# A change to a kernel

A Trainium2 kernel in Tile for eight cores. Each change is traced through the code before it is run; then its result is given, and at the end why.

## The inputs

From the reference program:

~~~python
D_MODEL = 1024
BATCH = 1
SEQ = 1024
DEPTH = 1
GRID_W = 64
CTX_LEN = 256
CHUNK = 128
Q_BLOCK = 128
EPS = 1e-6
ROPE_THETA = 10000.0
N_MOD = 6
A_HEADS = 4
A_HEAD_DIM = 64
A_WIDTH = A_HEADS * A_HEAD_DIM
ATT_Q_HEADS = 8
ATT_KV_HEADS = 2
ATT_HEAD_DIM = 64
ATT_REP = ATT_Q_HEADS // ATT_KV_HEADS
ATT_WIDTH = ATT_Q_HEADS * ATT_HEAD_DIM
ATT_KV_WIDTH = ATT_KV_HEADS * ATT_HEAD_DIM
ATT_SCALE = ATT_HEAD_DIM ** -0.5
ROPE_AXIS_DIM = ATT_HEAD_DIM // 2
ROPE_AXIS_FREQS = ROPE_AXIS_DIM // 2
C_WIDTH = 256
D_MIX = A_WIDTH + ATT_WIDTH + C_WIDTH
D_FF = 2816
OFF_AU = 0
OFF_AV = OFF_AU + A_WIDTH
OFF_Q = OFF_AV + A_WIDTH
OFF_K = OFF_Q + ATT_WIDTH
OFF_V = OFF_K + ATT_KV_WIDTH
OFF_CB = OFF_V + ATT_KV_WIDTH
OFF_CC = OFF_CB + C_WIDTH
OFF_CH = OFF_CC + C_WIDTH
D_IN = OFF_CH + C_WIDTH
kernel_name = "hybrid_parallel_heads_diffusion_trunk"
_first_inputs = setup_float32
~~~

The reference program's inputs, by name, type and shape, before any split over the cores:

~~~text
x: bfloat16 [1, 1024, 1024]
c: bfloat16 [1, 1024]
ctx: bfloat16 [1, 256, 1024]
c_ctx: bfloat16 [1024]
w_mod: bfloat16 [1, 1024, 6144]
b_mod: bfloat16 [1, 6144]
norm1_g: bfloat16 [1, 1024]
w_in: bfloat16 [1, 1024, 2048]
q_norm_g: bfloat16 [1, 64]
k_norm_g: bfloat16 [1, 64]
gmlp_w: bfloat16 [1, 4, 128, 128]
gmlp_b: bfloat16 [1, 4, 128]
conv_c_w: bfloat16 [1, 3, 256]
w_out: bfloat16 [1, 1024, 1024]
norm2_g: bfloat16 [1, 1024]
ffn_up: bfloat16 [1, 1024, 5632]
ffn_conv_w: bfloat16 [1, 3, 5632]
ffn_down: bfloat16 [1, 2816, 1024]
final_g: bfloat16 [1024]
~~~

## The kernel

This version passes the check below.

~~~python
import numpy as np
import ml_dtypes
from contextlib import ExitStack
from concourse import mybir, bass
from concourse.libnrt import PhysicalAddress, get_dma_mask_from_physical, logical_to_physical_core_id
BF = mybir.dt.bfloat16
F32 = mybir.dt.float32
ALU = mybir.AluOpType
AF = mybir.ActivationFunctionType
AX = mybir.AxisListType
PSUM = bass.MemoryType.PSUM
G8 = [list(range(8))]
EPS = 1e-6
DEPTH = 3
def input_shard_spec():
    return {}
def _tables():
    t = np.arange(1024)
    row, col = (t // 64).astype(np.float64), (t % 64).astype(np.float64)
    inv = 10000.0 ** (-2.0 * np.arange(16) / 32.0)
    ang = np.stack([row[:, None] * inv, col[:, None] * inv], axis=1)
    c, s = np.cos(ang), np.sin(ang)
    cf = np.stack([c, c], axis=2).reshape(1024, 64)
    sf = np.stack([-s, s], axis=2).reshape(1024, 64)
    return np.concatenate([cf, sf], axis=1).astype(np.float32)
def _masks():
    m = np.zeros((8, 18), np.float32)
    for r in range(8):
        if r > 0:
            m[r, r - 1] = 1.0
            m[r, 16] = 1.0
        if r < 7:
            m[r, 8 + r + 1] = 1.0
            m[r, 17] = 1.0
    return m
def kernel(tc, ins, outs):
    nc = tc.nc
    out = outs[0]
    pe, dve, act, pool, sp = nc.tensor, nc.vector, nc.scalar, nc.gpsimd, nc.sync
    rope_d = nc.inline_tensor(_tables(), name="rope_tab")
    mask_d = nc.inline_tensor(_masks(), name="halo_mask")
    id_d = nc.inline_tensor(np.eye(128).astype(ml_dtypes.bfloat16), name="ident_tab")
    sel = np.zeros((4, 2, 128), np.float32)
    for t in range(2):
        for p in range(128):
            sel[2 * t + p // 64, t, p] = 1.0
    sel_d = nc.inline_tensor(sel.astype(ml_dtypes.bfloat16), name="sel_tab")
    x_d = ins["x"][0]
    ctx_d = ins["ctx"][0]
    w_mod = ins["w_mod"][0]
    b_mod = ins["b_mod"][0]
    w_in = ins["w_in"][0]
    w_out = ins["w_out"][0]
    f_up = ins["ffn_up"][0]
    f_dn = ins["ffn_down"][0]
    f_cw = ins["ffn_conv_w"][0]
    pid = nc.partition_id()
    SYNC = mybir.DependencyInfo(mybir.DependencyClass.Sync, mybir.DependencyReason.DATA)
    def after(a, b):
        tc.add_manual_dep(a.ins, b.ins.name, SYNC, reason="order")
    es = ExitStack()
    with es:
        es.enter_context(tc.manual_schedule())
        wp = es.enter_context(tc.sbuf_pool(name="wp", bufs=1))
        cp = es.enter_context(tc.sbuf_pool(name="cp", bufs=1))
        er_cm = tc.sbuf_pool(name="er", bufs=1)
        er = er_cm.__enter__()
        ps1 = tc.tile_pool(name="ps1", bufs=1, space=PSUM)
        p1 = ps1.__enter__()
        win = wp.tile([128, 8, 2048], BF, name="win", offset=0)
        wm1 = wp.tile([128, 8, 256], BF, name="wm1", offset=32768)
        wm2 = wp.tile([128, 8, 512], BF, name="wm2", offset=36864)
        wout = wp.tile([128, 8, 1024], BF, name="wout", offset=45056)
        cx = [wp.tile([128, 1024], BF, name=f"cx{t}", offset=135168 + 2048 * t) for t in range(2)]
        cv = er.tile([128, 2, 8], BF, name="cv")
        xt = cp.tile([128, 1024], BF, name="xt")
        ident = cp.tile([128, 128], BF, name="ident")
        stream = []
        def wload(dst, src, hold=None):
            d = sp.dma_start(dst, src)
            if len(stream) >= DEPTH:
                after(d, stream[-DEPTH])
            if hold is not None:
                after(d, hold)
            stream.append(d)
        sp.dma_start(cx[0][:], ctx_d[0:128, :])
        act.preload_act_table_set("natural_log_exp_and_others")
        sp.dma_start(xt[:], x_d[bass.ds(pid * 128, 128), :])
        act.dma_start(ident[:], id_d[:, :])
        r1 = er.tile([10, 128], BF, name="r1")
        act.dma_start(r1[0:8, :], ins["norm1_g"][0].rearrange("(t p) -> t p", p=128))
        act.dma_start(r1[8:10, :], b_mod[bass.ds(pid * 256, 256)].rearrange("(t p) -> t p", p=128))
        wload(wm1[:], w_mod[:, bass.ds(pid * 256, 256)].rearrange("(p j) n -> p j n", p=128))
        win_v = w_in.rearrange("(k p) n -> p k n", p=128)
        wload(win[:, :, 1024:1280], win_v[:, :, 1024:1280])
        pool.dma_start(cv[:, 0, :], ins["c"][0].rearrange("(p j) -> p j", p=128))
        pool.dma_start(cv[:, 1, :], ins["c_ctx"].rearrange("(p j) -> p j", p=128))
        qg = cp.tile([128, 2, 64], BF, name="qg")
        pool.dma_start(qg[:, 0, :], ins["q_norm_g"][0:1, :].partition_broadcast(128))
        pool.dma_start(qg[:, 1, :], ins["k_norm_g"][0:1, :].partition_broadcast(128))
        rope = er.tile([128, 128], F32, name="rope")
        pool.dma_start(rope[:], rope_d[bass.ds(pid * 128, 128), :])
        mk = cp.tile([128, 18], F32, name="mk")
        pool.dma_start(mk[:], mask_d[bass.ds(pid, 1), :].partition_broadcast(128))
        r2 = er.tile([18, 128], BF, name="r2")
        pool.dma_start(r2[0:4, :], b_mod[bass.ds(pid * 512 + 2048, 512)].rearrange("(t p) -> t p", p=128))
        pool.dma_start(r2[4:12, :], ins["norm2_g"][0].rearrange("(t p) -> t p", p=128))
        pool.dma_start(r2[12:18, :], ins["conv_c_w"][0].rearrange("w (t p) -> (w t) p", p=128))
        ones = cp.tile([128, 128], BF, name="ones")
        dve.memset(ones[:], 1.0)
        wz = cp.tile([128, 512], BF, name="wz")
        dve.memset(wz[:], 0.0)
        epsb = cp.tile([128, 1], F32, name="epsb")
        dve.memset(epsb[:], EPS)
        wps = p1.tile([128, 512], F32, name="wps")
        def warm(n, rhs=None):
            for _ in range(n):
                pe.matmul(wps[:], lhsT=ones[:], rhs=wz[:] if rhs is None else rhs, start=True, stop=True)
        def rsq(dst, src):
            act.activation(dst, src, AF.Ln, bias=epsb[0:src.shape[0], :])
            return act.activation(dst, dst, AF.Exp, scale=-0.5)
        th = er.tile([128, 2, 8], F32, name="th")
        dve.tensor_scalar(th[:], cv[:], -1.0, 80.0, ALU.mult, ALU.min)
        ssq = cp.tile([128, 4], F32, name="ssq")
        rs = cp.tile([128, 4], F32, name="rs")
        junk = cp.tile([128, 1024], BF, name="junk")
        sc = cp.tile([128, 2, 8], BF, name="sc")
        act.activation(junk[:], cx[0][:], AF.Square, scale=1.0 / 32, accum_out=ssq[:, 2:3])
        rsq(rs[:, 2:3], ssq[:, 2:3])
        act.activation(th[:], th[:], AF.Exp)
        dve.tensor_scalar(th[:], th[:], 1.0, None, ALU.add)
        dve.reciprocal(th[:], th[:])
        dve.tensor_tensor(sc[:], th[:], cv[:], ALU.mult)
        act.activation(junk[:], xt[:], AF.Square, scale=1.0 / 32, accum_out=ssq[:, 0:1])
        rsq(rs[:, 0:1], ssq[:, 0:1])
        warm(4, xt[:, 0:512])
        r1t = cp.tile([128, 10], F32, name="r1t")
        g1n, bm1 = r1t[:, 0:8], r1t[:, 8:10]
        xn = wp.tile([128, 1024], BF, name="xn", offset=129536)
        cxn = [wp.tile([128, 1024], BF, name=f"cxn{t}", offset=139264 + 2048 * t) for t in range(2)]
        hT = er.tile([128, 8, 130], BF, name="hT")
        hcT = wp.tile([128, 8, 256], BF, name="hcT", offset=147456)
        xT = cp.tile([128, 8, 128], BF, name="xT")
        xnT = er.tile([128, 8, 128], BF, name="xnT")
        cxT = wp.tile([128, 8, 256], BF, name="cxT", offset=143360)
        def trans8(src, dsts, engs):
            for half in range(2):
                tp = p1.tile([128, 4, 128], BF, name="tp", tag="tp", bufs=4)
                for k in range(4):
                    kk = half * 4 + k
                    pe.transpose(tp[:, k, :], src[:, kk * 128:(kk + 1) * 128], ident[:])
                (act.copy if engs[half] else dve.tensor_copy)(dsts(half), tp[:])
        dve.tensor_scalar(cxn[0][:], cx[0][:], rs[:, 2:3], None, ALU.mult)
        r1p = p1.tile([128, 10], BF, name="r1p", tag="tp", bufs=4)
        pe.transpose(r1p[:], r1[:], ident[0:10, 0:10])
        dve.tensor_copy(r1t[:], r1p[:])
        gm = p1.tile([128, 2, 2], F32, name="gm", tag="pj", bufs=3)
        for t in range(2):
            for j in range(8):
                pe.matmul(gm[:, t, :], lhsT=wm1[:, j, t * 128:(t + 1) * 128], rhs=sc[:, :, j], start=(j == 0), stop=(j == 7))
        m1 = cp.tile([128, 2, 2], F32, name="m1")
        M1 = cp.tile([128, 8, 2, 2], F32, name="M1")
        m1i = dve.tensor_tensor(m1[:], gm[:], bm1.unsqueeze(2).to_broadcast([128, 2, 2]), ALU.add)
        with tc.collective(replica_groups=G8, shared_outs=[M1[:]], sems=1) as cc:
            inc = cc.remote_dma_broadcast_einops(M1[:], m1[:], remote_sem=cc.sems[0], repeat="R p t v -> S p R t v")
            cc.wait_inc(cc.sems[0], inc, acquire=[M1[:]])
        KV = cp.tile([128, 8, 272], BF, name="KV")
        ccm = tc.collective(replica_groups=G8, shared_outs=[KV[:]], sems=1)
        cc = ccm.__enter__()
        dve.tensor_scalar(xn[:], xt[:], rs[:, 0:1], None, ALU.mult)
        warm(2)
        win_q = win[:, :, 512:1024]
        wload(cx[1][:], ctx_d[128:256, :], hold=m1i)
        for k in range(2):
            wload(win[:, k * 4:k * 4 + 4, 512:1024], win_v[:, k * 4:k * 4 + 4, 512:1024])
        wload(win[:, :, 256:512], win_v[:, :, 256:512])
        r3 = er.tile([44, 3, 128], BF, name="r3")
        pool.dma_start(r3[:], f_cw.rearrange("w (t p) -> t w p", p=128))
        trans8(xn, lambda h: xnT[:, h * 4:h * 4 + 4, :], (0, 0))
        cxp = []
        for half in range(2):
            tp = p1.tile([128, 4, 128], BF, name="tp", tag="tp", bufs=4)
            for k in range(4):
                kk = half * 4 + k
                pe.transpose(tp[:, k, :], cxn[0][:, kk * 128:(kk + 1) * 128], ident[:])
            cxp.append(tp)
        warm(1)
        M1v = M1[:].rearrange("p r t v -> p (r t) v")
        A1 = cp.tile([128, 8, 2], F32, name="A1")
        dve.scalar_tensor_tensor(A1[:], M1v[:, 8:16, :], 1.0, g1n.unsqueeze(2).to_broadcast([128, 8, 2]), ALU.add, ALU.mult)
        def modul(dst, src, k, v, on_act):
            if on_act:
                act.activation(dst, src, AF.Identity, scale=A1[:, k, v:v + 1], bias=M1v[:, k, v:v + 1])
            else:
                dve.tensor_scalar(dst, src, A1[:, k, v:v + 1], M1v[:, k, v:v + 1], ALU.mult, ALU.add)
        for k in range(8):
            modul(hT[:, k, 1:129], xnT[:, k, :], k, 0, k % 3 == 1)
        act.copy(cxT[:, 0:4, 0:128], cxp[0][:])
        rc = er.tile([128, 2, 2, 64], F32, name="rc")
        def rope_tab(i):
            s_ = 0.125 if i == 0 else 1.0
            dve.scalar_tensor_tensor(rc[:, i, 0, :], rope[:, 0:64], s_, qg[:, i, :], ALU.mult, ALU.mult)
            gsw = qg[:, i, :].rearrange("p (a h f) -> p a h f", a=2, h=2)
            osw = rc[:, i, 1, :].rearrange("p (a h f) -> p a h f", a=2, h=2)
            rsw = rope[:, 64:128].rearrange("p (a h f) -> p a h f", a=2, h=2)
            for hh in range(2):
                dve.scalar_tensor_tensor(osw[:, :, hh, :], rsw[:, :, hh, :], s_, gsw[:, :, 1 - hh, :], ALU.mult, ALU.mult)
        rope_tab(1)
        dve.tensor_copy(cxT[:, 4:8, 0:128], cxp[1][:])
        kv = p1.tile([128, 256], F32, name="kv", tag="pj", bufs=3)
        for k in range(8):
            pe.matmul(kv[:], lhsT=hT[:, k, 1:129], rhs=win[:, k, 1024:1280], start=(k == 0), stop=(k == 7))
        kvs = cp.tile([128, 272], BF, name="kvs")
        for e in range(2):
            pool.tensor_copy(kvs[:, 256 + 8 * e:264 + 8 * e], hT[:, :, 1 + 127 * e])
        def rope_pre(e, dst, src, b_, nh, i):
            av_ = dst.rearrange("p (h d) -> p h d", d=64)
            s3 = src.rearrange("p (h d) -> p h d", d=64)
            e.tensor_tensor(av_, s3, rc[:, i, 0, :].unsqueeze(1).to_broadcast([128, nh, 64]), ALU.mult)
            s5 = src.rearrange("p (h a t f) -> p h a t f", a=2, t=2, f=16)
            b5 = b_.rearrange("p (h a t f) -> p h a t f", a=2, t=2, f=16)
            r4 = rc[:, i, 1, :].rearrange("p (a t f) -> p a t f", a=2, t=2)
            for t in range(2):
                e.tensor_tensor(b5[:, :, :, t, :], s5[:, :, :, 1 - t, :],
                                r4[:, :, t, :].unsqueeze(1).to_broadcast([128, nh, 2, 16]), ALU.mult)
            return e.tensor_tensor(dst, dst, b_, ALU.add)
        s1 = er.tile([128, 16], F32, name="s1")
        kvf = er.tile([128, 256], F32, name="kvf")
        act.copy(kvf[:], kv[:])
        for g in range(2):
            act.activation(junk[:, g * 64:g * 64 + 64], kvf[:, g * 64:g * 64 + 64], AF.Square, scale=0.125, accum_out=s1[:, 12 + g:13 + g])
        pool.tensor_copy(kvs[:, 128:256], kvf[:, 128:256])
        xtp = []
        for half in range(2):
            tp = p1.tile([128, 4, 128], BF, name="tp", tag="tp", bufs=4)
            for k in range(4):
                kk = half * 4 + k
                pe.transpose(tp[:, k, :], xt[:, kk * 128:(kk + 1) * 128], ident[:])
            xtp.append(tp)
        kn = er.tile([128, 128], F32, name="kn")
        kr = er.tile([128, 128], BF, name="kr")
        rb = er.tile([128, 512], F32, name="rb")
        rope_pre(dve, kn[:], kvf[:, 0:128], rb[:, 0:128], 2, 1)
        rsq(s1[:, 12:14], s1[:, 12:14])
        act.activation(junk[:], cx[1][:], AF.Square, scale=1.0 / 32, accum_out=ssq[:, 3:4])
        rsq(rs[:, 3:4], ssq[:, 3:4])
        dve.tensor_tensor(kr[:].rearrange("p (h d) -> p h d", d=64), kn[:].rearrange("p (h d) -> p h d", d=64),
                          s1[:, 12:14].unsqueeze(2).to_broadcast([128, 2, 64]), ALU.mult)
        warm(7)
        tk = p1.tile([128, 128], BF, name="tk", tag="tp", bufs=4)
        pe.transpose(tk[:], kr[:], ident[:])
        rp = p1.tile([128, 150], BF, name="rp", tag="tp", bufs=4)
        r2p, r3p = rp[:, 0:18], rp[:, 18:150].rearrange("p (w t) -> p w t", w=3)
        pe.transpose(r2p, r2[:], ident[0:18, 0:18])
        for w in range(3):
            pe.transpose(r3p[:, w, :], r3[:, w, :], ident[0:44, 0:44])
        kvi = dve.tensor_copy(kvs[:, 0:128], tk[:])
        rope_tab(0)
        dve.tensor_copy(xT[:, 4:8, :], xtp[1][:])
        dve.tensor_scalar(cxn[1][:], cx[1][:], rs[:, 3:4], None, ALU.mult)
        fg = cp.tile([128, 1024], BF, name="fg")
        inc = cc.remote_dma_broadcast_einops(KV[:], kvs[:], remote_sem=cc.sems[0], repeat="R p f -> S p R f")
        cc.wait_inc(cc.sems[0], inc, acquire=[KV[:]])
        ccm.__exit__(None, None, None)
        gbr = cp.tile([4, 128], BF, name="gbr")
        pool.dma_start(gbr[:], ins["gmlp_b"][0])
        selt = cp.tile([4, 2, 128], BF, name="selt")
        pool.dma_start(selt[:], sel_d[:, :, :])
        wcb = wp.tile([128, 8, 256], BF, name="wcb", offset=32768)
        for c in (0, 1536, 1792):
            wload(win[:, :, c:c + 256], win_v[:, :, c:c + 256], hold=kvi if c == 0 else None)
        wm2_v = w_mod[:, bass.ds(pid * 512 + 2048, 512)].rearrange("(p j) n -> p j n", p=128)
        for h in range(2):
            wload(wm2[:, h * 4:h * 4 + 4, :], wm2_v[:, h * 4:h * 4 + 4, :])
        wload(wcb[:], win_v[:, :, 1280:1536])
        wout_v = w_out.rearrange("(k p) n -> p k n", p=128)
        for h in range(4):
            wload(wout[:, h * 2:h * 2 + 2, :], wout_v[:, h * 2:h * 2 + 2, :])
        up_v = f_up.rearrange("(k p) (a n) -> p k a n", p=128, a=2)
        dn_v = f_dn.rearrange("(i p) n -> p i n", p=128)
        wup, wdn = [], []
        def load_up(i, hold=None):
            t = wp.tile([128, 8, 2, 256], BF, name=f"wup{i}", offset=45056 + 16384 + i * 8192)
            for a in (1, 0):
                wload(t[:, :, a, :], up_v[:, :, a, i * 256:(i + 1) * 256], hold=hold if a == 1 else None)
            wup.append(t)
        def load_dn(i):
            t = wp.tile([128, 2, 1024], BF, name=f"wdn{i}", offset=i * 4096)
            wload(t[:], dn_v[:, 2 * i:2 * i + 2, :])
            wdn.append(t)
        def halo(dst, src, tmp, red):
            for s in range(2):
                dve.tensor_tensor(tmp[:, s, :, :], src(s), mk[:, s * 8:(s + 1) * 8].unsqueeze(1).to_broadcast([128, 8, 8]), ALU.mult)
            dve.tensor_reduce(red, tmp, AX.X, ALU.add)
            dve.tensor_copy(dst[:, :, 0], red[:, 0, :])
            dve.tensor_copy(dst[:, :, 129], red[:, 1, :])
        ht_ = cp.tile([128, 2, 8, 8], F32, name="ht_")
        hr_ = cp.tile([128, 2, 8], F32, name="hr_")
        qf = er.tile([128, 512], F32, name="qf")
        qn = wp.tile([128, 512], F32, name="qn", offset=133120)
        qr = er.tile([128, 512], BF, name="qr")
        sq = er.tile([128, 512], F32, name="sq")
        qp = p1.tile([128, 512], F32, name="qp", tag="pj", bufs=3)
        def q_proj(ks):
            for k in ks:
                pe.matmul(qp[:].rearrange("p (j g d) -> p j g d", g=2, d=64), lhsT=hT[:, k, 1:129],
                          rhs=win_q[:, k, :].rearrange("p (g j d) -> p j g d", g=2, d=64), start=(k == 0), stop=(k == 7))
        act.copy(xT[:, 0:4, :], xtp[0][:])
        r2t = cp.tile([128, 18], F32, name="r2t")
        act.copy(r2t[:], r2p)
        bm2, g2n = r2t[:, 0:4], r2t[:, 4:12]
        ccw = r2t[:, 12:18].rearrange("p (w t) -> p w t", w=3)
        fcwf = cp.tile([128, 3, 44], F32, name="fcwf")
        act.copy(fcwf[:], r3p)
        q_proj(range(4))
        trans8(cxn[1], lambda h: cxT[:, h * 4:h * 4 + 4, 128:256], (0, 1))
        q_proj(range(4, 8))
        modul(hcT[:, 5, :], cxT[:, 5, :], 5, 1, True)
        for k in (0, 1, 2, 3, 4, 6, 7):
            modul(hcT[:, k, :], cxT[:, k, :], k, 1, False)
        for h in range(2):
            act.copy(qf[:, h * 256:h * 256 + 256], qp[:, h * 256:h * 256 + 256])
        act.activation(sq[:], qf[:], AF.Square, scale=0.125)
        rope_pre(pool, qn[:, 0:256], qf[:, 0:256], rb[:, 0:256], 4, 0)
        rope_pre(pool, qn[:, 256:512], qf[:, 256:512], rb[:, 256:512], 4, 0)
        gw = er.tile([128, 4, 128], BF, name="gw")
        pool.dma_start(gw[:], ins["gmlp_w"][0].rearrange("h p q -> p h q"))
        kvc = [p1.tile([128, 256], F32, name=f"kvc{t}", tag="pj", bufs=3) for t in range(2)]
        for k in range(8):
            for t in range(2):
                pe.matmul(kvc[t][:, 0:128], lhsT=hcT[:, k, t * 128:(t + 1) * 128], rhs=win[:, k, 1024:1152], start=(k == 0), stop=(k == 7))
        for t in range(2):
            for k in range(8):
                pe.matmul(wps[:, t * 128:(t + 1) * 128], lhsT=hcT[:, k, t * 128:(t + 1) * 128], rhs=win[:, k, 1152:1280], start=(k == 0), stop=(k == 7))
        QT = [cp.tile([128, 2, 128], BF, name=f"QT{i}") for i in range(2)]
        def q_norm(e, h):
            e.tensor_tensor(qr[:, h * 256:h * 256 + 256].rearrange("p (h d) -> p h d", d=64),
                            qn[:, h * 256:h * 256 + 256].rearrange("p (h d) -> p h d", d=64),
                            s1[:, h * 4:h * 4 + 4].unsqueeze(2).to_broadcast([128, 4, 64]), ALU.mult)
        def q_trans(tq, h):
            for j in range(2):
                pe.transpose(tq[:, j, :], qr[:, h * 256 + j * 128:h * 256 + j * 128 + 128], ident[:])
        KcT = cp.tile([128, 256], BF, name="KcT")
        Vc = cp.tile([128, 2, 128], BF, name="Vc")
        kcb = er.tile([128, 2, 2, 64], BF, name="kcb")
        kg = er.tile([128, 4, 64], F32, name="kg")
        mixT = cp.tile([128, 8, 128], BF, name="mixT")
        wsT = cp.tile([128, 4, 128], BF, name="wsT")
        def projT(dsts, c0, n):
            for t, d in enumerate(dsts):
                if d is None:
                    continue
                for k in range(8):
                    pe.matmul(d, lhsT=win[:, k, c0 + t * 128:c0 + (t + 1) * 128],
                              rhs=hT[:, k, 0:130] if n == 130 else hT[:, k, 1:129], start=(k == 0), stop=(k == 7))
        gg = er.tile([128, 512], F32, name="gg")
        sqc = er.tile([128, 4, 64], F32, name="sqc")
        dve.tensor_reduce(s1[:, 0:8], sq[:].rearrange("p (h d) -> p h d", d=64), AX.X, ALU.add)
        for t in range(2):
            act.activation(sqc[:, 2 * t:2 * t + 2, :], kvc[t][:, 0:128].rearrange("p (h d) -> p h d", d=64), AF.Square, scale=0.125)
        rsq(s1[:, 0:8], s1[:, 0:8])
        dve.tensor_reduce(s1[:, 8:12], sqc[:], AX.X, ALU.add)
        for t in range(2):
            dve.tensor_tensor(kg[:, 2 * t:2 * t + 2, :], kvc[t][:, 0:128].rearrange("p (h d) -> p h d", d=64),
                              qg[:, 1, :].unsqueeze(1).to_broadcast([128, 2, 64]), ALU.mult)
        rsq(s1[:, 8:12], s1[:, 8:12])
        act.copy(Vc[:], wps[:, 0:256].rearrange("p (t n) -> p t n", t=2))
        act.preload_act_table_set("gelu_apprx_tanh_and_others")
        avu = p1.tile([128, 512], F32, name="avu", tag="pj", bufs=3)
        for k in range(8):
            pe.matmul(avu[:, 0:256], lhsT=hT[:, k, 1:129], rhs=win[:, k, 256:512], start=(k == 0), stop=(k == 7))
        q_norm(dve, 0)
        q_norm(pool, 1)
        tk2 = p1.tile([128, 2, 128], BF, name="tk2", tag="tp", bufs=4)
        tq0 = p1.tile([128, 2, 128], BF, name="tq", tag="tp", bufs=4)
        q_trans(tq0, 0)
        dve.tensor_tensor(kcb[:].rearrange("p t g d -> p (t g) d"), kg[:], s1[:, 8:12].unsqueeze(2).to_broadcast([128, 4, 64]), ALU.mult)
        dve.tensor_copy(QT[0][:], tq0[:])
        def au_proj(t, ks):
            for k in ks:
                pe.matmul(avu[:, 256 + 128 * t:384 + 128 * t], lhsT=win[:, k, t * 128:(t + 1) * 128], rhs=hT[:, k, 1:129], start=(k == 0), stop=(k == 7))
        au_proj(0, range(4))
        for t in range(2):
            pe.transpose(tk2[:, t, :], kcb[:, t, :, :], ident[:])
        au_proj(0, range(4, 8))
        au_proj(1, range(8))
        dve.tensor_copy(KcT[:], tk2[:].rearrange("p t n -> p (t n)"))
        halo(hT[:], lambda s: KV[:, :, 264 - 8 * s:272 - 8 * s].rearrange("p r k -> p k r"), ht_[:], hr_[:])
        act.activation(gg[:], avu[:], AF.Gelu_apprx_tanh)
        act.preload_act_table_set("natural_log_exp_and_others")
        m2 = cp.tile([128, 4], F32, name="m2")
        M2 = cp.tile([128, 8, 4], F32, name="M2")
        M2v = M2[:].rearrange("p r t -> p (r t)")
        G1 = M2v[:, 0:8]
        B2 = M2v[:, 8:16]
        A2 = cp.tile([128, 8], F32, name="A2")
        g2r = xt[:].rearrange("p (f n) -> p f n", f=8)
        ps1.__exit__(None, None, None)
        for i in range(4):
            load_up(i)
            load_dn(i)
        ps2 = tc.tile_pool(name="ps2", bufs=1, space=PSUM, reuse_waits="tile")
        p2 = ps2.__enter__()
        SS = [p2.tile([128, 1536], F32, name=f"S{i}", offset=6144 * i) for i in range(2)]
        TT = [p2.tile([128, 512], F32, name=f"T{i}", offset=12288 + 2048 * i) for i in range(2)]
        Sb = [SS[i][:, 0:1280] for i in range(2)]
        pt0 = TT[0][:, 0:256].bitcast(BF).rearrange("p (t n) -> p t n", n=128)
        pt1 = TT[1][:, 0:384].bitcast(BF).rearrange("p (t n) -> p t n", n=128)
        Oa = TT[0][:, 256:512].rearrange("p (j g d) -> p j g d", g=2, d=64)
        Ob2 = TT[1][:, 384:512].rearrange("p (g d) -> p g d", d=64)
        Op = [Oa[:, 0, :, :], Oa[:, 1, :, :], Ob2, Oa[:, 0, :, :]]
        Pb = [wp.tile([128, 1280], BF, name=f"P{i}", offset=126976 + i * 2560) for i in range(2)]
        PTb = [wp.tile([128, 10, 128], BF, name=f"PT{i}", offset=135168 + i * 2560) for i in range(2)]
        sums = cp.tile([128, 8], F32, name="sums")
        nmx = cp.tile([128, 8], F32, name="nmx")
        rin = cp.tile([128, 8], F32, name="rin")
        Ob = cp.tile([128, 8, 64], BF, name="Ob")
        def scores(n):
            j, g = n // 2, n % 2
            pr = slice(g * 64, g * 64 + 64)
            S = Sb[n % 2]
            q_ = QT[j // 2][pr, j % 2, :]
            for r in range(2):
                pe.matmul(S[:, r * 512:(r + 1) * 512], lhsT=q_, rhs=KV[pr, r * 4:(r + 1) * 4, 0:128], start=True, stop=True)
            pe.matmul(S[:, 1024:1280], lhsT=q_, rhs=KcT[pr, :], start=True, stop=True)
        def rowmax(n):
            dve.tensor_reduce(nmx[:, n:n + 1], Sb[n % 2], AX.X, ALU.max, negate=True)
        def expo(n):
            act.activation(Pb[n % 2][:], Sb[n % 2], AF.Exp, bias=nmx[:, n:n + 1], accum_out=sums[:, n:n + 1])
        def transp(n, ts=range(10)):
            for t in ts:
                pe.transpose(pt0[:, t, :] if t < 4 else pt1[:, t - 4, :], Pb[n % 2][:, t * 128:(t + 1) * 128], ident[:])
        def evac_a(n):
            act.copy(PTb[n % 2][:, 0:4, :], pt0)
        def evac_d(n):
            dve.tensor_copy(PTb[n % 2][:, 4:10, :], pt1)
        def pv(n):
            g = n % 2
            for t in range(10):
                rhs = KV[:, t, 128 + g * 64:192 + g * 64] if t < 8 else Vc[:, t - 8, g * 64:g * 64 + 64]
                pe.matmul(Op[n // 2][:, g, :], lhsT=PTb[n % 2][:, t, :], rhs=rhs, start=(t == 0), stop=(t == 9))
        Obv = Ob[:].rearrange("p (g j) d -> p j g d", g=2)
        def normo(j, src, c):
            dve.tensor_tensor(Obv[:, j:j + c, :, :], src, rin[:, 2 * j:2 * j + 2 * c].rearrange("p (j g) -> p j g", g=2).unsqueeze(3).to_broadcast([128, c, 2, 64]), ALU.mult)
        mo = [None] * 8
        def mo_part(f, ks, first, last):
            for i, k in enumerate(ks):
                pe.matmul(mo[f][:, 0:128], lhsT=wout[:, k, f * 128:(f + 1) * 128], rhs=mixT[:, k, :],
                          start=(first and i == 0), stop=(last and i == len(ks) - 1))
        def o_trans(dst, hs):
            for i, t in enumerate(hs):
                pe.transpose(dst[:, i, :], Ob[:, 2 * t:2 * t + 2, :], ident[:])
        ug = gg[:, 256:512].rearrange("p (t n) -> p t n", t=2)
        vg = gg[:, 0:256].rearrange("p (h d) -> p h d", d=64)
        mu = cp.tile([128, 4], F32, name="mu")
        var = cp.tile([128, 4], F32, name="var")
        vsq = cp.tile([128, 4, 64], F32, name="vsq")
        vln = cp.tile([128, 4, 64], BF, name="vln")
        zz = cp.tile([128, 2, 130], F32, name="zz")
        ccs = cp.tile([128, 2, 130], F32, name="ccs")
        yy = cp.tile([128, 2, 128], F32, name="yy")
        y2 = rb[:, 0:256].rearrange("p (t n) -> p t n", t=2)
        def short_conv():
            for w in range(3):
                dst = yy[:] if w == 0 else y2
                pool.tensor_tensor(dst, zz[:, :, w:w + 128], ccw[:, w, :].unsqueeze(2).to_broadcast([128, 2, 128]), ALU.mult)
                if w:
                    pool.tensor_tensor(yy[:], yy[:], y2, ALU.add)
        scores(0)
        rowmax(0)
        scores(1)
        rowmax(1)
        expo(0)
        expo(1)
        slot = TT[1][:, 384:512]
        pcc = TT[0][:, 0:260].rearrange("p (t n) -> p t n", t=2)
        pch = TT[1][:, 0:260].rearrange("p (t n) -> p t n", t=2)
        tq1 = slot.bitcast(BF).rearrange("p (t n) -> p t n", t=2)
        projT([pcc[:, t, :] for t in range(2)], 1536, 130)
        dve.tensor_copy(ccs[:], pcc)
        projT([pch[:, t, :] for t in range(2)], 1792, 130)
        dve.tensor_reduce(mu[:], vg, AX.X, ALU.add)
        dve.tensor_scalar(mu[:], mu[:], 1.0 / 64, None, ALU.mult)
        gm2 = TT[1][:, 260:264]
        for t in range(4):
            for j in range(8):
                pe.matmul(gm2[:, t:t + 1], lhsT=wm2[:, j, t * 128:(t + 1) * 128], rhs=sc[:, 0, j:j + 1], start=(j == 0), stop=(j == 7))
        for _ in range(2):
            pe.matmul(TT[1][:, 264:512], lhsT=ones[:], rhs=wz[:, 0:248], start=True, stop=True)
        scores(2)
        dve.tensor_tensor(zz[:], pch, ccs[:], ALU.mult)
        dve.tensor_tensor(m2[:], gm2, bm2, ALU.add)
        pool.tensor_tensor(vg, vg, mu[:].unsqueeze(2).to_broadcast([128, 4, 64]), ALU.subtract)
        pool.tensor_tensor(vsq[:], vg, vg, ALU.mult)
        with tc.collective(replica_groups=G8, shared_outs=[M2[:]], sems=1) as cc:
            inc = cc.remote_dma_broadcast_einops(M2[:], m2[:], remote_sem=cc.sems[0], repeat="R p t -> S p R t")
            cc.wait_inc(cc.sems[0], inc, acquire=[M2[:]])
        rowmax(2)
        short_conv()
        for n in range(6):
            if 0 < n < 6:
                scores(n + 2)
            if n > 0:
                pv(n - 1)
            transp(n)
            if n == 0:
                q_trans(tq1, 1)
            elif n < 4:
                for _ in range(2):
                    pe.matmul(slot, lhsT=ones[:], rhs=wz[:, 0:128], start=True, stop=True)
            if 0 < n < 7:
                expo(n + 1)
            if 0 < n < 6:
                rowmax(n + 2)
            evac_a(n)
            evac_d(n)
            if n == 0:
                dve.tensor_copy(QT[1][:], tq1)
        def pcb_proj(t):
            for k in range(8):
                pe.matmul(pcb[:, t, :], lhsT=wcb[:, k, t * 128:(t + 1) * 128], rhs=hT[:, k, 1:129], start=(k == 0), stop=(k == 7))
        for f in (0, 1):
            mo[f] = p2.tile([128, 512], F32, name=f"mo{f}", offset=2048 * f)
        b2 = p2.tile([128, 512], F32, name="b2", offset=4096)
        pcb = mo[0][:, 0:256].rearrange("p (t n) -> p t n", t=2)
        tw = mo[1][:, 256:512].bitcast(BF).rearrange("p (h n) -> p h n", h=4)
        to = b2[:, 0:128].bitcast(BF).rearrange("p (t n) -> p t n", t=2)
        mx = b2[:, 256:512].rearrange("p (t n) -> p t n", t=2)
        dve.reciprocal(rin[:, 0:4], sums[:, 0:4])
        dve.tensor_reduce(var[:], vsq[:], AX.X, ALU.add)
        dve.tensor_scalar(var[:], var[:], 1.0 / 64, None, ALU.mult)
        pcb_proj(0)
        transp(6, range(4))
        pv(5)
        transp(6, range(4, 10))
        expo(7)
        dve.tensor_copy(PTb[0][:, 0:4, :], pt0)
        normo(0, Oa, 2)
        evac_d(6)
        pcb_proj(1)
        dve.tensor_tensor(mixT[:, 6:8, :], pcb, yy[:], ALU.mult)
        dve.reciprocal(rin[:, 4:6], sums[:, 4:6])
        transp(7)
        rsq(var[:], var[:])
        pool.tensor_tensor(vln[:], vg, var[:].unsqueeze(2).to_broadcast([128, 4, 64]), ALU.mult)
        HB = cp.tile([128, 8, 2, 8], BF, name="HB")
        ccm = tc.collective(replica_groups=G8, shared_outs=[HB[:]], sems=1)
        cc = ccm.__enter__()
        pool.tensor_copy(g2r, M2v[:, 24:32].unsqueeze(2).to_broadcast([128, 8, 128]))
        evac_a(7)
        evac_d(7)
        o_trans(to, (0, 2))
        for h in range(4):
            pe.transpose(tw[:, h, :], gw[:, h, :], ident[:])
        pv(6)
        act.copy(wsT[:], tw)
        dve.tensor_copy(mixT[:, 2:5:2, :], to)
        normo(2, Ob2.unsqueeze(1), 1)
        for f in (3, 4, 5):
            mo[f] = p2.tile([128, 512], F32, name=f"mo{f}", offset=2048 * f)
            mo_part(f, (6, 7), True, False)
        pv(7)
        dve.reciprocal(rin[:, 6:8], sums[:, 6:8])
        normo(3, Oa[:, 0:1, :, :], 1)
        for f in (3, 4, 5):
            mo_part(f, (2, 4), False, False)
        for t in range(2):
            for h in (2 * t, 2 * t + 1):
                pe.matmul(mx[(h % 2) * 64:(h % 2) * 64 + 64, t, :], lhsT=vln[:, h, :], rhs=wsT[:, h, :], start=True, stop=False)
            pe.matmul(mx[:, t, :], lhsT=selt[:, t, :], rhs=gbr[:], start=False, stop=True)
        dve.tensor_tensor(mixT[:, 0:2, :], mx, ug, ALU.mult)
        for f in (0, 1):
            mo_part(f, (6, 7, 2, 4), True, False)
        mo[2] = p2.tile([128, 512], F32, name="mo2", offset=4096)
        to2 = TT[1][:, 0:128].bitcast(BF).rearrange("p (t n) -> p t n", t=2)
        o_trans(to2, (1, 3))
        for f in (3, 4, 5, 0, 1):
            mo_part(f, (0, 1), False, False)
        mo_part(2, (6, 7, 2, 4, 0, 1), True, False)
        mo[6], mo[7] = mo[0], mo[1]
        dve.tensor_copy(mixT[:, 3:6:2, :], to2)
        dve.scalar_tensor_tensor(A2[:], M2v[:, 16:24], 1.0, g2n, ALU.add, ALU.mult)
        er_cm.__exit__(None, None, None)
        wk = es.enter_context(tc.sbuf_pool(name="wk", bufs=2, reuse_waits="tile"))
        lt = es.enter_context(tc.sbuf_pool(name="lt", bufs=1, reuse_waits="tile"))
        x1T = lt.tile([128, 8, 128], F32, name="x1T")
        x1b = KV[:].rearrange("p r f -> p (r f)")[:, 0:1024].rearrange("p (f n) -> p f n", f=8)
        sq2 = junk[:].rearrange("p (f n) -> p f n", f=8)
        u2 = lt.tile([128, 8, 128], F32, name="u2")
        msq = TT[0][:, 0:128]
        for f in range(8):
            mo_part(f, (3, 5) if f < 6 else (2, 3, 4, 5, 6, 7, 0, 1), f >= 6, True)
            dve.scalar_tensor_tensor(x1T[:, f, :], mo[f][:, 0:128], G1[:, f:f + 1], xT[:, f, :], ALU.mult, ALU.add)
            act.activation(sq2[:, f, :], x1T[:, f, :], AF.Square, scale=1.0 / 32)
            pool.tensor_copy(x1b[:, f, :], x1T[:, f, :])
        for f in range(8):
            pe.matmul(msq, lhsT=ones[:], rhs=sq2[:, f, :], start=(f == 0), stop=(f == 7))
        rr = ccs[:, 0, 0:128]
        rsq(rr, msq)
        act.preload_act_table_set("silu_and_others")
        tx = TT[1][:].bitcast(BF).rearrange("p (f n) -> p f n", n=128)
        for f in range(8):
            pe.transpose(tx[:, f, :], x1b[:, f, :], ident[:])
        g2p = [None, None]
        for h in (1, 0):
            g2p[h] = TT[0] if h == 0 else p2.tile([128, 512], F32, name="g2p1", offset=8192)
            for t in range(4):
                pe.matmul(g2p[h][:, t * 128:(t + 1) * 128], lhsT=g2r[:, h * 4 + t, :], rhs=ident[:], start=True, stop=True)
        for _ in range(3):
            pe.matmul(mo[3][:], lhsT=ones[:], rhs=wz[:], start=True, stop=True)
        x1 = lt.tile([128, 1024], BF, name="x1")
        g2b = lt.tile([128, 1024], BF, name="g2b")
        h2T = lt.tile([128, 8, 130], BF, name="h2T")
        hb = lt.tile([128, 2, 8], BF, name="hb")
        hf = lt.tile([128, 2, 8], F32, name="hf")
        for e in range(2):
            c = 127 * e
            dve.scalar_tensor_tensor(hf[:, e, :], x1T[:, :, c], rr[:, c:c + 1], A2[:], ALU.mult, ALU.mult)
        hbi = dve.tensor_tensor(hb[:], hf[:], B2.unsqueeze(1).to_broadcast([128, 2, 8]), ALU.add)
        inc = cc.remote_dma_broadcast_einops(HB[:], hb[:], remote_sem=cc.sems[0], repeat="R p e k -> S p R e k")
        cc.wait_inc(cc.sems[0], inc, acquire=[HB[:]])
        ccm.__exit__(None, None, None)
        YOn = [wp.tile([128, 1024], BF, name=f"YOn{r}", offset=45056 + 2048 * r) for r in range(1, 3)]
        YOh = [wp.tile([128, 512], BF, name=f"YOh{h}", offset=45056 + 6144 + 1024 * h) for h in range(2)]
        YOb = [wp.tile([128, 4, 256], BF, name=f"YOb{i}", offset=45056 + 8192 + 2048 * i) for i in range(4)]
        for t in YOn + YOh + YOb:
            pool.memset(t[:], 0.0)
        for ks, dv in (((0, 1), (0,)), ((2, 3), (1,)), ((4, 5, 6, 7), (6, 7))):
            dve.tensor_tensor(u2[:, ks[0]:ks[-1] + 1, :], x1T[:, ks[0]:ks[-1] + 1, :],
                                    rr.unsqueeze(1).to_broadcast([128, len(ks), 128]), ALU.mult)
            for k in dv:
                dve.tensor_scalar(h2T[:, k, 1:129], u2[:, k, :], A2[:, k:k + 1], B2[:, k:k + 1], ALU.mult, ALU.add)
        for k in (2, 3, 4, 5):
            act.activation(h2T[:, k, 1:129], u2[:, k, :], AF.Identity, scale=A2[:, k:k + 1], bias=B2[:, k:k + 1])
        act.copy(g2b[:, 512:1024], g2p[1][:])
        us = [p2.tile([128, 130], F32, name=f"u{i}", offset=2048 * i) for i in range(6)]
        dn = []
        gts = [None] * 22
        for i in range(4, 11):
            load_up(i, hold=hbi if i == 4 else None)
            load_dn(i)
        wload(fg[:], ins["final_g"].rearrange("(a n) -> a n", a=1).partition_broadcast(128))
        def down(i):
            for n in range(2):
                pe.matmul(dn[n][:], lhsT=gts[i][:], rhs=wdn[i // 2][:, i % 2, n * 512:(n + 1) * 512], start=(i == 0), stop=(i == 21))
        def up(i, a, cols):
            wt = wup[i // 2]
            c0 = (i % 2) * 128
            for k in range(8):
                pe.matmul(us[(2 * i + a) % 6][:, cols], lhsT=wt[:, k, a, c0:c0 + 128], rhs=h2T[:, k, cols], start=(k == 0), stop=(k == 7))
        def conv_t(i, a):
            t1 = wk.tile([128, 128], F32, name="t1", tag=f"t1{a}", bufs=2)
            act.activation(t1[:], us[(2 * i + a) % 6][:, 1:129], AF.Copy, scale=fcwf[:, 1, a * 22 + i:a * 22 + i + 1])
            return t1
        def conv_d(i, a, w, t1):
            t2 = wk.tile([128, 128], F32, name="t2", tag=f"t{2 + w // 2}{a}", bufs=2)
            dve.scalar_tensor_tensor(t2[:], us[(2 * i + a) % 6][:, w:w + 128], fcwf[:, w, a * 22 + i:a * 22 + i + 1], t1[:], ALU.mult, ALU.add)
            return t2
        def conv(i, a):
            t1 = conv_t(i, a)
            return conv_d(i, a, 2, conv_d(i, a, 0, t1))
        def fin(i, cvd):
            sg = wk.tile([128, 128], F32, name="sg", tag="sg", bufs=2)
            act.activation(sg[:], cvd[1][:], AF.Silu)
            gt = wk.tile([128, 128], BF, name="gt", tag="gt", bufs=5)
            (dve if i == 21 else pool).tensor_tensor(gt[:], sg[:], cvd[0][:], ALU.mult)
            gts[i] = gt
        pend = None
        nd = 0
        for i in range(22):
            cvd = [None, None]
            if i == 0:
                for k in range(8):
                    for ii in range(2):
                        for a in range(2):
                            pe.matmul(us[2 * ii + a][:, 1:129], lhsT=wup[0][:, k, a, ii * 128:ii * 128 + 128], rhs=h2T[:, k, 1:129],
                                      start=(k == 0), stop=(k == 7))
                halo(h2T[:], lambda s: HB[:, :, 1 - s, :].rearrange("p r k -> p k r"), ht_[:], hr_[:])
                for ii in range(2):
                    for a in range(2):
                        up(ii, a, slice(0, 130, 129))
            for a in (1, 0):
                if i >= 2:
                    up(i, a, slice(0, 130))
                if i < 21:
                    cvd[a] = conv(i, a)
                else:
                    cvd[a] = conv_t(i, a)
                if a == 1 and pend is not None:
                    fin(*pend)
                    pend = None
            pend = (i, cvd)
            if i == 1:
                act.copy(x1[:], TT[1][:].bitcast(BF))
                act.copy(g2b[:, 0:512], g2p[0][:])
                for n in range(2):
                    dn.append(p2.tile([128, 512], F32, name=f"dn{n}", offset=12288 + 2048 * n))
            if i >= 4 and i != 20:
                for _ in range(2 if nd < i - 2 else 1):
                    down(nd)
                    nd += 1
        for w in (0, 2):
            for a in (1, 0):
                cvd[a] = conv_d(21, a, w, cvd[a])
        fin(*pend)
        act.preload_act_table_set("natural_log_exp_and_others")
        while nd < 22:
            down(nd)
            nd += 1
        x2 = wp.tile([128, 1024], BF, name="x2", offset=61440)
        xg = wp.tile([128, 1024], BF, name="xg", offset=61440 + 2048)
        xm = wp.tile([128, 1024], BF, name="xm", offset=61440 + 4096)
        xd = wp.tile([128, 512], BF, name="xd", offset=61440 + 6144)
        fs = cp.tile([128, 4], F32, name="fs")
        fe = cp.tile([128, 1], F32, name="fe")
        fr = lt.tile([128, 1], F32, name="fr")
        yo = wp.tile([128, 1024], BF, name="yo", offset=61440 + 8704)
        s0, s1_, s2, s3 = slice(0, 512), slice(512, 1024), slice(512, 832), slice(832, 1024)
        act.copy(xd[:], dn[1][:])
        dve.tensor_tensor(xm[:, s0], dn[0][:], g2b[:, s0], ALU.mult)
        dve.tensor_tensor(x2[:, s0], xm[:, s0], x1[:, s0], ALU.add)
        act.activation(junk[:, s0], x2[:, s0], AF.Square, scale=1.0 / 32, accum_out=fs[:, 0:1])
        pool.tensor_tensor(xg[:, s0], x2[:, s0], fg[:, s0], ALU.mult)
        dve.tensor_tensor(xm[:, s1_], xd[:], g2b[:, s1_], ALU.mult)
        dve.tensor_tensor(x2[:, s1_], xm[:, s1_], x1[:, s1_], ALU.add)
        act.activation(junk[:, s2], x2[:, s2], AF.Square, scale=1.0 / 32, accum_out=fs[:, 1:2])
        dve.scalar_tensor_tensor(xm[:, s3], x2[:, s3], 1.0 / 1024, x2[:, s3], ALU.mult, ALU.mult, accum_out=fs[:, 2:3])
        dve.scalar_tensor_tensor(fe[:], fs[:, 0:1], EPS, fs[:, 2:3], ALU.add, ALU.add)
        act.activation(fr[:], fs[:, 1:2], AF.Ln, bias=fe[:])
        dve.tensor_tensor(xg[:, s1_], x2[:, s1_], fg[:, s1_], ALU.mult)
        act.activation(fr[:], fr[:], AF.Exp, scale=-0.5)
        dve.tensor_scalar(yo[:], xg[:], fr[:], None, ALU.mult)
        ps2.__exit__(None, None, None)
        ov = out[0].rearrange("(r p) n -> p r n", p=128)
        act.dma_start(ov[:, 0, :], yo[:])
        with tc.collective(replica_groups=G8, shared_outs=[t[:] for t in YOn + YOh + YOb], sems=8) as cc:
            for arm in tc.SwitchCoreId([mybir.EngineType.Pool], n=256):
                rank = arm.logical % 8
                def phys(r):
                    return logical_to_physical_core_id(arm.logical - rank + r, arm.node_id_4, trn_type="TRN2")
                dst = phys(0)
                pa = PhysicalAddress.from_phys(dst)
                to_root = dict(pid=pa.pnc, routing_id=pa.rid, dma_engine_mask=get_dma_mask_from_physical(arm.pa.phys, dst))
                if rank == 0:
                    cc.wait_entry_barrier(synchronizes=[t[:] for t in YOn + YOh + YOb])
                    n = [get_dma_mask_from_physical(phys(r), dst).bit_count() for r in range(8)]
                    for r in range(1, 3):
                        cc.wait_inc(cc.sems[r - 1], n[r], acquire=[YOn[r - 1][:]])
                    for h in range(2):
                        cc.wait_inc(cc.sems[(2, 7)[h]], n[3], acquire=[YOh[h][:]])
                    for i in range(4):
                        cc.wait_inc(cc.sems[3 + i], sum(n[4:]), acquire=[YOb[i][:]])
                elif rank == 3:
                    for h in range(2):
                        cc.remote_dma(YOh[h][:], yo[:, h * 512:(h + 1) * 512], remote_sem=cc.sems[(2, 7)[h]], **to_root)
                elif rank < 4:
                    cc.remote_dma(YOn[rank - 1][:], yo[:], remote_sem=cc.sems[rank - 1], **to_root)
                else:
                    for i in range(4):
                        cc.remote_dma(YOb[i][:, rank - 4, :], yo[:, i * 256:(i + 1) * 256], remote_sem=cc.sems[3 + i], **to_root)
        sp.dma_start(ov[:, 1, :], YOn[0][:])
        act.dma_start(ov[:, 2, :], YOn[1][:])
        sp.dma_start(ov[:, 3, 0:512], YOh[0][:])
        sp.dma_start(ov[:, 4:8, 0:256], YOb[0][:])
        act.dma_start(ov[:, 3, 512:1024], YOh[1][:])
        for i in range(1, 4):
            (act if i % 2 else sp).dma_start(ov[:, 4:8, i * 256:(i + 1) * 256], YOb[i][:])
~~~

## The check

Each version is built for the chip and then run in the instruction-level simulator with its race detector on. The run must end, and the outputs must be finite and agree with the reference within bounds. A version can fail by a data race, a semaphore race, a deadlock, NaN or inf, wrong values, a read of memory that it has not written, or a refusal by the build. The simulator fills memory that was never written with NaN and refuses most reads of bytes that still belong to an earlier tile. Tile gives a tile its slot at its first write; tiles of one tag take their slots in the order in which the code first writes them, while other ready work may be reordered; a deadlock over slots is found when the kernel is built.

## Change 1, to the kernel above

~~~diff
--- before.py
+++ after.py
@@ -703,7 +703,6 @@
             for a in (1, 0):
                 cvd[a] = conv_d(21, a, w, cvd[a])
         fin(*pend)
-        act.preload_act_table_set("natural_log_exp_and_others")
         while nd < 22:
             down(nd)
             nd += 1
@@ -726,9 +725,8 @@
         act.activation(junk[:, s2], x2[:, s2], AF.Square, scale=1.0 / 32, accum_out=fs[:, 1:2])
         dve.scalar_tensor_tensor(xm[:, s3], x2[:, s3], 1.0 / 1024, x2[:, s3], ALU.mult, ALU.mult, accum_out=fs[:, 2:3])
         dve.scalar_tensor_tensor(fe[:], fs[:, 0:1], EPS, fs[:, 2:3], ALU.add, ALU.add)
-        act.activation(fr[:], fs[:, 1:2], AF.Ln, bias=fe[:])
+        pool.tensor_scalar(fr[:], fs[:, 1:2], fe[:], -0.5, ALU.add, ALU.pow)
         dve.tensor_tensor(xg[:, s1_], x2[:, s1_], fg[:, s1_], ALU.mult)
-        act.activation(fr[:], fr[:], AF.Exp, scale=-0.5)
         dve.tensor_scalar(yo[:], xg[:], fr[:], None, ALU.mult)
         ps2.__exit__(None, None, None)
         ov = out[0].rearrange("(r p) n -> p r n", p=128)
~~~

### Trace

1. The diff has two hunks, three edits.
 - Hunk 1 removes `act.preload_act_table_set("natural_log_exp_and_others")` after `fin(*pend)`: ScalarE's active table only.
 - Hunk 2 replaces `act.activation(fr[:], fs[:, 1:2], AF.Ln, bias=fe[:])` with `pool.tensor_scalar(fr[:], fs[:, 1:2], fe[:], -0.5, ALU.add, ALU.pow)`, touching `fr`, `fs` and `fe`, each F32 with one column used, in SBUF.
 - Hunk 2 also removes the `AF.Exp` activation on `fr`. No PSUM bank, explicit semaphore, tag or shape changes.

2. Does the removed preload leave a ScalarE function without its table? After the edit, ScalarE runs `act.copy(xd[:], dn[1][:])` and two `AF.Square` activations with `accum_out`, then only `act.dma_start`. `Ln` and `Exp` are gone from the tail, so nothing there needs the natural-log set. The set left active is `silu_and_others`. The Trainium skill, on activation LUTs, lists copy among the cheap functions in every set and gives square a budget of 1 ULP beside identity and relu; it also says a back-end pass puts a load before each activation that needs one. A missing explicit preload therefore costs time at most. The Silu of `fin(21, …)` comes before the removed line and keeps its set.

3. Are the operands of the new instruction legal? Input `fs[:, 1:2]` is [128, 1] F32 in SBUF, from `cp`. The first scalar, `fe[:]`, is [128, 1] F32 from `cp`; the second is an immediate. Output `fr` is [128, 1] F32 from `lt`. The engine is GpSimd, which has no PSUM access, and no operand is in PSUM. Dtypes agree and the output is not low precision. The Trainium skill does not list which ALU operations GpSimd takes, so `ALU.pow` on this engine stays the one open point about the instruction; no printed line and no stated rule forbids it.

4. Is the value the same? `fs[:, 0:1]` holds the mean-square share of columns 0 to 511, as `scale=1.0 / 32` squares to 1/1024. `fs[:, 1:2]` holds columns 512 to 831, and `fs[:, 2:3]` columns 832 to 1023 through `1.0 / 1024`. `fe` is `fs0 + EPS + fs2`. The old pair gave exp(-0.5 * ln(fs1 + fe)). The new op computes (fs1 + fe) first, then raises it to -0.5. Operand order matters for pow: the running value is the base and the scalar the exponent, as elsewhere in this code op0 and op1 take the stream on the left (`tensor_scalar(th[:], cv[:], -1.0, 80.0, ALU.mult, ALU.min)` is symmetric and does not settle it, but `ALU.subtract` in `tensor_tensor(vg, vg, mu…)` is left to right). The base is at least 1e-6, hence positive, so no NaN and no division by zero arises.

5. Correction to step 4: that subtract is a `tensor_tensor`, so it supports the order only by analogy. With the opposite order the result would be (-0.5) to a fractional power, a NaN; the conventional `(in op0 s0) op1 s1` reading gives the intended value.

6. Who writes the inputs before the read? `fs[:, 1:2]` comes from the second ScalarE Square; `fe` from the VectorE `scalar_tensor_tensor`. Both appear earlier in the text under the same names, and Tile derives a wait on each. `fr` now has its first write on GpSimd. It comes from `lt`, opened with `reuse_waits="tile"` over space `er` gave back, so the first writer takes the waits for earlier tenants whichever engine it is. `dve.tensor_scalar(yo[:], xg[:], fr[:], …)` then waits for GpSimd instead of ScalarE.

7. Is there a cycle or a Pool neighbour problem? On GpSimd `xg[:, s0]` comes before the new op, and the `SwitchCoreId` arms with `remote_dma` from `yo` come later. The new op waits on `fs1` and `fe`, which depend on `x2` and not on later Pool work. VectorE's order is `fe`, `xg[:, s1_]`, `yo`; `fe` precedes any wait on `fr`. No cycle exists. The skill page on GPSIMD warns that consecutive Pool instructions do not order its cores against each other; here the new op reads nothing the preceding Pool multiply wrote, so the warning does not bite.

8. Do later users lose an order that the removed lines carried? `junk`, `yo` and the output DMAs never touched `fr`. `act.dma_start(ov[:, 0, :], yo[:])` depends on `yo` itself. PSUM closing by `ps2.__exit__` follows reads of `dn` only, which are unchanged.

9. No fault was found. The riskiest new access is VectorE's read of `fr` from a GpSimd write, closed by the dependency that Tile records on `fr` at the `yo` line. The residual doubt is pow on GpSimd being refused by the build. The forecast is that the version passes.

Verdict before the run: it passes the check (chance of passing: 86 in 100).

### Result

The version was refused by the build.

~~~text
AssertionError: tensor_scalar on nc.gpsimd: op0=add and op1=pow must each be one of bypass, add, subtract, mult, max, min, is_equal, is_gt, is_ge, is_le, is_lt, the Pool engine's TENSOR_SCALAR op set (neuron-cc: NCC_IXCG966 "Instruction engine check failed (Pool)"; a bit-vector op pair is a Vector-engine-only form there, NCC_IBIR766). not_equal and the bit-vector ops run on nc.vector.tensor_scalar; divide, pow, mod and abs_max on neither engine's tensor_scalar
~~~

## Trying a fix

The message refuses the instruction that the change added, `pool.tensor_scalar(fr[:], fs[:, 1:2], fe[:], -0.5, ALU.add, ALU.pow)`. Its `op0=add` is in the listed Pool set and its `op1=pow` is not. Step 3 left that point open. The message also puts pow on neither engine's `tensor_scalar`, so moving the line to `dve` would fail too; no other printed line uses `ALU.pow`. A repair has to supply `(fs1 + fe) ** -0.5` from permitted operations without bringing `Ln`, `Exp` or the preload back to ScalarE. GpSimd can keep the sum. VectorE already takes `reciprocal`, multiply and add, so averaging steps `s = (s + v / s) / 2` from `s = (1 + v) / 2`, and one reciprocal at the end, give the value. Columns 0 and 1 of `mu`, which has no later reader, serve as scratch.

~~~diff
--- before.py
+++ after.py
@@ -726,6 +726,12 @@
         dve.scalar_tensor_tensor(xm[:, s3], x2[:, s3], 1.0 / 1024, x2[:, s3], ALU.mult, ALU.mult, accum_out=fs[:, 2:3])
         dve.scalar_tensor_tensor(fe[:], fs[:, 0:1], EPS, fs[:, 2:3], ALU.add, ALU.add)
-        pool.tensor_scalar(fr[:], fs[:, 1:2], fe[:], -0.5, ALU.add, ALU.pow)
+        pool.tensor_tensor(fr[:], fs[:, 1:2], fe[:], ALU.add)
         dve.tensor_tensor(xg[:, s1_], x2[:, s1_], fg[:, s1_], ALU.mult)
+        dve.tensor_scalar(mu[:, 0:1], fr[:], 0.5, 0.5, ALU.mult, ALU.add)
+        for _ in range(10):
+            dve.reciprocal(mu[:, 1:2], mu[:, 0:1])
+            dve.scalar_tensor_tensor(mu[:, 0:1], mu[:, 1:2], fr[:], mu[:, 0:1], ALU.mult, ALU.add)
+            dve.tensor_scalar(mu[:, 0:1], mu[:, 0:1], 0.5, None, ALU.mult)
+        dve.reciprocal(fr[:], mu[:, 0:1])
         dve.tensor_scalar(yo[:], xg[:], fr[:], None, ALU.mult)
         ps2.__exit__(None, None, None)
~~~

No `pow` remains, and each new instruction has a form that the kernel already uses on its engine. No tile is added, so space totals stay. Ten steps bring the root to about fp32 accuracy for mean squares from roughly 1.5e-5 to 6.5e4, and an iterate stays positive outside that range. The risks are a mean square far outside it and a second fault, such as a table matter, that the build refusal hid. Both look small. Chance of passing: 88 in 100.

The patched version gave wrong values.

~~~text
AssertionError: relative error 4.392288e-02 > 2e-2
assert 0.04392287904441397 < 0.02
~~~

### A second try, on top of the first

The refusal is gone, and a fault of the first patch shows: its range was too narrow. The message gives one relative error, `0.04392287904441397` against `0.02`; it names no element and no mean square. The start `(1 + v) / 2` lies a factor of about `sqrt(v) / 2` above the root when `v` is large. Each step turns a factor `r` into `(r + 1 / r) / 2`, so a far start only halves. From 500, which is `v` near 1e6, ten steps leave about 1.03, a few per cent off, the size of error reported. A very small `v` errs the same way. The likely cause is therefore such a mean square. `Ln` and `Exp` had no such range limit. With this start, a repair has to supply enough halvings plus about four closing steps; the loop's count sets how many there are.

~~~diff
--- before.py
+++ after.py
@@ -729,5 +729,5 @@
         dve.tensor_tensor(xg[:, s1_], x2[:, s1_], fg[:, s1_], ALU.mult)
         dve.tensor_scalar(mu[:, 0:1], fr[:], 0.5, 0.5, ALU.mult, ALU.add)
-        for _ in range(10):
+        for _ in range(32):
             dve.reciprocal(mu[:, 1:2], mu[:, 0:1])
             dve.scalar_tensor_tensor(mu[:, 0:1], mu[:, 1:2], fr[:], mu[:, 0:1], ALU.mult, ALU.add)
~~~

Thirty-two steps allow a starting factor of about 2 to the 28th before the closing steps, so any mean square that `EPS` leaves possible and any up to about 1e17 reaches its root in fp32. Extra steps at the root are harmless. No tile or wait pattern is new. The risk is that the error has another source, such as a ScalarE table after the removed preload, since the message shows no value of `v`. Chance of passing: 80 in 100.

The patched version passed the check.

The run confirms that the build accepts the patched lines and that 32 steps bring the values within bounds; it was not run on a chip. Only the count differs from the failed try, so ten steps were too few, but no printed value gives the mean square. The patch cures the fault. It gives up the root on GpSimd, which keeps the sum, and puts 98 VectorE instructions before the write of `yo`. No other printed line uses `ALU.pow`.

## Why change 1 failed

The rule that decides the case stands in the build's message: both operations of a `tensor_scalar` on GpSimd must come from a fixed set, and pow is outside it. The refusal concerns that choice alone; operands, shapes and ordering play no part. Before the change these lines were protected because the inverse root was an `AF.Ln` and an `AF.Exp` on ScalarE, with no `tensor_scalar` on GpSimd.

The first try then showed a fault of its own, which was not in the change. An averaging iteration with a fixed count is right only for inputs whose start it can bring to the root in that count. For this iteration the count must cover about one halving for each factor of two between start and root, plus about four closing steps.

On a chip. The build refuses this version, so no program exists and nothing reaches a chip.

The trace in hindsight. Step 3 went wrong. It asked whether the operands were legal, checked memory, shape and dtype, then left `ALU.pow` as an open point because "no printed line and no stated rule forbids it". The absence of a rule was taken as permission. In the printed passing code, Pool's arithmetic calls use only mult, add and subtract, and no instruction on any engine uses pow; every inverse root is `AF.Ln` then `AF.Exp` on ScalarE, through `rsq` or, for `fr`, in the two lines that the diff removes. The passing code has no `pool.tensor_scalar` either. That is a warning, not proof: the exact set stands only in the message.

Steps 4 and 5 argue about the operand order of pow in an instruction that cannot be built; step 5 is right to withdraw the support of step 4. Step 9 named the refusal as residual doubt but ranked it below a pass. Step 2 holds in the check: the patched version passes without the removed preload. Step 8 says that the output DMAs and `yo` never touched `fr`, although the line that writes `yo` reads `fr[:]`; step 6 has that dependency right, so nothing rests on the slip.

To carry over. When a change moves arithmetic to GpSimd's tensor_scalar, check each ALU operation against that engine's permitted set as well as its operands; pow is in neither GpSimd's nor VectorE's `tensor_scalar` set. An operation used nowhere in the passing kernel should stay an open refusal risk. Where an iteration replaces such an operation, its step count must cover the inputs' whole range.
